# A change to a kernel

A Trainium2 kernel in Tile for eight cores. Each change is traced through the code before it is run; then its result is given, and at the end why.

## The inputs

From the reference program:

~~~python
D_MODEL = 1024
BATCH = 1
SEQ = 1024
DEPTH = 1
GRID_W = 64
CTX_LEN = 256
D_HY = D_MODEL // 4
D_HG = D_MODEL // 2
D_FN = D_MODEL // 4
D_MIX = D_HY + D_HG + D_FN
HY_ORDER = 2
HY_SHORT_CONV = 3
HY_BANDS = 16
HY_EMB_DIM = 1 + 2 * HY_BANDS
HY_FILTER_HIDDEN = 64
HY_DECAY_TARGET = 1e-2
HY_FAST_DECAY_PCT = 0.3
HY_SLOW_DECAY_PCT = 1.5
D_HY_PROJ = (HY_ORDER + 1) * D_HY
HG_HEAD_DIM = 128
HG_HEADS = D_HG // HG_HEAD_DIM
HG_CHUNK = 64
HG_PROJ = 5 * D_HG
FN_GROUPS = 4
FN_GROUP_DIM = D_FN // FN_GROUPS
D_PROJ = D_HY_PROJ + HG_PROJ + D_FN
N_EXPERTS = 16
N_GROUPS = 4
EXPERTS_PER_GROUP = N_EXPERTS // N_GROUPS
TOP_K = 2
D_EXPERT = 512
N_MOD = 6
RMS_EPS = 1e-6
POS_BASE = 10000.0
kernel_name = "hybrid_hyena_hgrn2_fnet_moe_dit"
~~~

The reference program's inputs, by name, type and shape, before any split over the cores:

~~~text
x: bfloat16 [1, 1024, 1024]
c: bfloat16 [1, 1024]
ctx: bfloat16 [1, 256, 1024]
c_ctx: bfloat16 [1024]
ada_w: bfloat16 [1, 1024, 6144]
ada_b: bfloat16 [1, 6144]
norm1_g: bfloat16 [1, 1024]
norm2_g: bfloat16 [1, 1024]
w_in: bfloat16 [1, 1024, 3584]
w_out: bfloat16 [1, 1024, 1024]
hy_conv_w: bfloat16 [1, 3, 768]
hy_conv_b: bfloat16 [1, 768]
hy_filt_w1: bfloat16 [1, 33, 64]
hy_filt_b1: bfloat16 [1, 64]
hy_filt_w2: bfloat16 [1, 64, 64]
hy_filt_b2: bfloat16 [1, 64]
hy_filt_w3: bfloat16 [1, 64, 1024]
hy_filt_freq: bfloat16 [1, 64]
hy_bias: bfloat16 [1, 2, 256]
hy_norm_g: bfloat16 [1, 256]
hg_lower_bounds: bfloat16 [1, 2, 512]
hg_norm_g: bfloat16 [1, 512]
fn_w: bfloat16 [1, 4, 64, 64]
fn_b: bfloat16 [1, 256]
fn_norm_g: bfloat16 [1, 256]
router_w: bfloat16 [1024, 16]
router_b: bfloat16 [16]
moe_w_gate: bfloat16 [1, 16, 1024, 512]
moe_w_up: bfloat16 [1, 16, 1024, 512]
moe_w_down: bfloat16 [1, 16, 512, 1024]
final_norm_g: bfloat16 [1024]
~~~

## The kernel

This version passes the check below. Parts that the changes do not touch are left out, as marked.

~~~python
import math
import numpy as np
import concourse.bass as bass
from concourse import mybir
F32 = mybir.dt.float32
BF = mybir.dt.bfloat16
I32 = mybir.dt.int32
U8 = mybir.dt.uint8
U32 = mybir.dt.uint32
AF = mybir.ActivationFunctionType
OP = mybir.AluOpType
AX = mybir.AxisListType
ALL = ("core_a", "core_b", "hbm")
GROUPS = [list(range(8))]
# ... lines 15 to 21 left out
def _tables():
# ... lines 23 to 36 left out
    t["rowsel"] = np.repeat((np.arange(2)[:, None] == (np.arange(128) // 64)[None]), 3, axis=0).astype(np.float32)
# ... lines 38 to 48 left out
    for i, sg in enumerate((1, -1)):
# ... lines 50 to 72 left out
    t["ident"] = eye.astype(np.float32)
    p = np.arange(128)
    t["iota"] = np.tile(np.arange(176, dtype=np.float32), (128, 1))
# ... lines 76 to 82 left out
    t["selw"] = zw
# ... lines 84 to 87 left out
    t["vals"] = va.reshape(128, 24)
# ... lines 89 to 92 left out
    t["pack2"] = np.concatenate([t["tri"], t["selw"], t["c64"], t["vals"]], 1)
# ... lines 94 to 96 left out
def kernel(tc, ins, outs):
# ... lines 98 to 108 left out
    from contextlib import ExitStack
    with ExitStack() as st:
        P = st.enter_context(tc.sbuf_pool(name="main", bufs=1))
        RS = st.enter_context(tc.sbuf_pool(name="rsq", bufs=2))
        PS = st.enter_context(tc.psum_pool(name="ps", bufs=8))
        stB = st.enter_context(ExitStack())
        B = stB.enter_context(tc.sbuf_pool(name="bmid", bufs=1))
        stE = stB.enter_context(ExitStack())
        E = stE.enter_context(tc.sbuf_pool(name="early", bufs=1))
        def ps(shape=(128, 512), dt=F32, name="ps"):
            return PS.tile(list(shape), dt, name=name, tag="ps")
        V, A, G, PE, DMA = nc.vector, nc.scalar, nc.gpsimd, nc.tensor, nc.sync
        negh = P.tile([128, 4], F32, name="negh")
        G.memset(negh[:], -0.5)
        def rsqrt(out, mean_sq, p=128, n=1):
            t = RS.tile([128, 4], F32, name="rq", bufs=4)
# ... lines 125 to 133 left out
        ident, jf, rowsel = pack1[:, 0, :], pack1[:, 1, :], pack1[0:6, 2, :]
# ... lines 135 to 146 left out
        G.dma_start(out=fw1[0:33], in_=ins["hy_filt_w1"][0])
        G.dma_start(out=fw1[33:66], in_=ins["hy_filt_w1"][0])
        fw2 = P.tile([64, 64], BF, name="fw2")
        G.dma_start(out=fw2[:], in_=ins["hy_filt_w2"][0])
        fbr = P.tile([3, 64], BF, name="fbr")
        G.dma_start(out=fbr[0:1], in_=ins["hy_filt_b1"][:, :])
        G.dma_start(out=fbr[1:2], in_=ins["hy_filt_b2"][:, :])
        G.dma_start(out=fbr[2:3], in_=ins["hy_filt_freq"][:, :])
        for i, row in enumerate((pid, rev)):
# ... lines 156 to 193 left out
        junk = P.tile([128, 1024], BF, name="junk")
# ... lines 195 to 213 left out
        def mlp_mm(i, n):
            pf = ps((64, 512))
            sl = slice(512 * n, 512 * n + 512)
            if i == 0:
                PE.matmul(pf[:], lhsT=fw1[:], rhs=zt[:, sl], start=True, stop=True)
            else:
                PE.matmul(pf[:], lhsT=w2f[:], rhs=h1[:, sl], start=True, stop=True)
            return pf
        def mlp_act(i, n, pf):
            fa, fk = fak[:, 0, :], fak[:, 1, :]
            V.tensor_scalar(out=fa, in0=pf[:], scalar1=fc[:, 5:6], scalar2=fc[:, 3 + i:4 + i], op0=OP.mult, op1=OP.add)
            V.tensor_scalar(out=fk, in0=fa, scalar1=RND, scalar2=None, op0=OP.add)
            V.scalar_tensor_tensor(out=fa, in0=fk, scalar=RND, in1=fa, op0=OP.subtract, op1=OP.subtract)
            A.activation((h1 if i == 0 else h2s)[:, 512 * n:512 * n + 512], fa, AF.Sin, scale=-TWO_PI)
        def mod_x(k, on_act=False):
            xk = xT[k // 4][:, :, k % 4, :]
            if on_act:
                A.activation(xk, xk, AF.Identity, scale=a1[:, k, 0:1], bias=mods[:, k, 0, 0:1])
# ... lines 232 to 234 left out
        with tc.manual_schedule(engines={ET.PE, ET.Activation, ET.DVE}):
# ... lines 236 to 238 left out
            for i, dst in enumerate((xf, xm_)):
                pp = ps((128, 512))
                PE.matmul(pp[:], lhsT=rowsel, rhs=rowt[i][:], start=True, stop=True)
                V.tensor_tensor(out=dst[:, 512:1024], in0=xbs[i][:, 512:1024], in1=poscol[:], op=OP.add)
                V.tensor_tensor(out=dst[:, 0:512], in0=xbs[i][:, 0:512], in1=pp[:], op=OP.add)
                A.activation(junk[:], dst[:], AF.Square, scale=1.0 / 32, accum_out=st1[:, i:i + 1])
            for c in range(2):
                A.activation(junk[:], cb[:, c, :], AF.Square, scale=1.0 / 32, accum_out=st1[:, 2 + c:3 + c])
            rsqrt(st1[:, 4:6], st1[:, 0:2], 128, 2)
            A.activation(xn[1][:], xm_[:], AF.Copy, scale=st1[:, 5:6])
# ... lines 249 to 253 left out
            PE.transpose(colp[:], rows[:], ident[0:30, 0:30])
# ... lines 255 to 258 left out
            V.tensor_tensor(out=mown[:], in0=pm[:], in1=cols[:, 24:26].unsqueeze(2).broadcast_to([128, 2, 2]), op=OP.add)
            with tc.collective(replica_groups=GROUPS, shared_outs=[mods[:]], sems=1, stream="m") as cc:
                inc = cc.remote_dma_broadcast_einops(mods[:], mown[:], remote_sem=cc.sems[0], repeat="R p j f -> S p R j f")
                cc.wait_inc(cc.sems[0], inc, acquire=[mods[:]])
            for i in range(2):
                pt = ps((128, 2, 512), BF)
                for d in range(2):
                    for k in range(4):
                        kk_ = 4 * i + k
                        PE.transpose(pt[:, d, 128 * k:128 * k + 128], xn[d][:, 128 * kk_:128 * kk_ + 128], (ident if d == 0 else jf))
                xv = xs[i][:].rearrange("p (h d) f -> p h d f", d=2)
                V.tensor_copy(xv[:, 0], pt[:])
                A.copy(xv[:, 3], pt[:])
                V.tensor_copy(xv[:, 1:3], xv[:, 0].unsqueeze(1).broadcast_to([128, 2, 2, 512]))
                with tc.collective(replica_groups=GROUPS, shared_outs=[xT[i][:]], sems=1, stream=f"x{i}") as cc:
                    inc = cc.remote_dma_broadcast_einops(xT[i][:].rearrange("p r k f -> p r (k f)"), xs[i][:], remote_sem=cc.sems[0], rearrange="R p S f -> S p R f")
                    cc.wait_inc(cc.sems[0], inc, acquire=[xT[i][:]])
            for c in range(2):
                A.activation(cn[:, c, :], cb[:, c, :], AF.Copy, scale=st1[:, 6 + c:7 + c])
            fp = ps((64, 3), BF)
            PE.transpose(fp[:], fbr[:], ident[0:3, 0:3])
# ... lines 280 to 292 left out
            for kk_ in range(8):
                src = ptc[kk_ // 4][:, kk_ % 4, :]
                if kk_ % 2:
                    A.activation(cT[:, kk_, :], src, AF.Identity, scale=a1[:, kk_, 1:2], bias=mods[:, kk_, 0, 1:2])
# ... lines 297 to 308 left out
        stE.close()
        W = stB.enter_context(tc.sbuf_pool(name="work", bufs=2, reuse_waits="tile"))
        fwd = [W.tile([128, 4, 1024], BF, name=f"fwd{i}", bufs=1) for i in range(2)]
        inv = [W.tile([128, 8, 512], BF, name=f"inv{i}", bufs=1) for i in range(2)]
        def XK(k, lo, n):
            return xT[k // 4][:, lo:lo + n, k % 4, :]
# ... lines 315 to 331 left out
        for i, nm in enumerate("ed"):
# ... lines 333 to 335 left out
        for i, nm in enumerate("ed"):
# ... lines 337 to 342 left out
        selw = pack2[:, 256:496]
        c64 = pack2[:, 496:752].rearrange("p (a c) -> p a c", a=2)
        fnw = P.tile([128, 2, 128], BF, name="fnw")
        G.memset(fnw[:], 0.0)
        for g in range(4):
            lo = 64 * (g % 2)
            DMA.dma_start(out=fnw[lo:lo + 64, g // 2, lo:lo + 64], in_=ins["fn_w"][0, g])
        fnb = P.tile([1, 256], BF, name="fnb")
        DMA.dma_start(out=fnb[:], in_=ins["fn_b"][:, :])
        wd = P.tile([128, 8, 1024], BF, name="wd")
        rw = P.tile([128, 8, 16], BF, name="rw")
        DMA.dma_start(out=rw[:], in_=ins["router_w"].rearrange("(k p) e -> p k e", p=128))
        rb = P.tile([128, 16], BF, name="rb")
        DMA.dma_start(out=rb[:], in_=ins["router_b"].rearrange("(o e) -> o e", o=1).broadcast_to([128, 16]))
        iota = P.tile([128, 176], F32, name="iota")
        DMA.dma_start(out=iota[:], in_=const("iota")[:])
        vals = P.tile([128, 8, 7], BF, name="vals")
        G.tensor_copy(vals[:, :, 0:3], pack2[:, 752:776].rearrange("p (a b) -> p a b", a=8))
        sto = P.tile([128, 8, 128], BF, name="sto")
        sth = P.tile([128, 8, 32], BF, name="sth")
        m0 = B.tile([128, 4, 128], BF, name="m0")
        G.memset(m0[:], 1.0)
        G.memset(m0[:, :, 0:1], 0.0)
        cmask = B.tile([128, 4, 128], U8, name="cmask")
        cmf = W.tile([128, 4, 128], F32, name="cmf", tag="f32", bufs=6)
        G.memset(cmf[:], 1.0)
        G.affine_select(out=cmf[:], in_=cmf[:], pattern=[[0, 4], [1, 128]], compare_op=OP.is_ge, fill=0.0, base=0, channel_multiplier=-1)
        G.tensor_copy(cmask[:], cmf[:])
        Amat = [B.tile([128, 4, 128], BF, name=f"Amat{i}") for i in range(2)]
        for a in Amat:
            G.memset(a[:], 0.0)
        kT = [B.tile([128, 4, 128], BF, name=f"kendT{i}") for i in range(3)]
        vJ = [B.tile([128, 4, 128], BF, name=f"vJ{i}") for i in range(3)]
        qe = [B.tile([128, 4, 128], BF, name=f"qe{i}") for i in range(3)]
# ... lines 377 to 380 left out
        def hgrn_f(idx, nch, is_ctx):
            N = 128 * nch
            pf = ps((128, 512))
            for k in range(8):
                PE.matmul(pf[:, 0:N], lhsT=win[:, k, 224:352], rhs=cT[:, k, :] if is_ctx else XK(k, 4 * idx, 4), start=(k == 0), stop=(k == 7))
            th = ths[idx] = W.tile([128, 512], F32, name="th", bufs=3)
            A.activation(th[:, 0:N], pf[:, 0:N], AF.Tanh, scale=0.5)
            kk = kks[idx] = W.tile([128, 512], BF, name="kk", bufs=3)
# ... lines 389 to 396 left out
        def hgrn_v(idx, nch, is_ctx):
# ... lines 398 to 402 left out
            (V.tensor_copy if idx == 1 else A.copy)(vJ[idx][:, 0:nch, :], pv[:, 0:nch, :])
# ... lines 404 to 406 left out
        def hgrn_log(idx):
            N = wide(idx)
            A.activation(ths[idx][:, 0:N], ths[idx][:, 0:N], AF.Ln, scale=0.5, bias=halfc[:])
        def hgrn_sum(idx):
            N = wide(idx)
            L = Ls[idx] = W.tile([128, 512], F32, name="L", tag="f32", bufs=6)
            V.tensor_tensor_scan(L[:, 0:N], m0[:, 0:N // 128, :].rearrange("p a b -> p (a b)"), ths[idx][:, 0:N], 0.0, OP.mult, OP.add)
            def dif(bs, ref, eng):
                D = W.tile([128, 512], F32, name=f"D{bs}", tag="f32", bufs=6)
                l3 = L[:, 0:N].rearrange("p (a b) -> p a b", b=bs)
                eng.tensor_tensor(out=D[:, 0:N].rearrange("p (a b) -> p a b", b=bs), in0=l3,
                                  in1=l3[:, :, ref:ref + 1].broadcast_to([128, N // bs, bs]), op=OP.subtract)
# ... lines 419 to 425 left out
        def hgrn_exp1(idx):
# ... lines 427 to 429 left out
            ke = kes[idx] = W.tile([128, 512], BF, name="ke", tag="bfx", bufs=5)
            A.activation(ke[:, 0:N], difs[idx, 128, 127][:, 0:N], AF.Exp, scale=-1.0)
# ... lines 432 to 434 left out
            kd = kds[idx] = W.tile([128, 512], BF, name="kd", tag="bfx", bufs=5)
            qd = qds[idx] = W.tile([128, 512], BF, name="qd", tag="bfx", bufs=5)
            D = difs[idx, 16, 7]
            A.activation(kd[:], D[:], AF.Exp, scale=-1.0)
# ... lines 439 to 441 left out
        def hgrn_exp2(idx):
            kk, qs = kks[idx], qss[idx]
            for h in (64, 16, 32):
# ... lines 445 to 448 left out
                A.activation(kh[:], Dv[:, :, 0:h], AF.Exp, scale=-1.0)
# ... lines 450 to 452 left out
            eq = W.tile([128, 512], BF, name="eq", tag="bfx", bufs=5)
            A.activation(eq[:], Ls[idx][:], AF.Exp)
            V.tensor_tensor(out=qe[idx][:].rearrange("p a b -> p (a b)"), in0=eq[:], in1=qs[:], op=OP.mult)
        def hgrn_mat(idx):
# ... lines 457 to 459 left out
            for c in range(nch):
                PE.transpose(pk[:, c, :], ke[:, 128 * c:128 * c + 128], ident)
            A.copy(kT[idx][:, 0:nch, :], pk[:, 0:nch, :])
# ... lines 463 to 476 left out
        def filt_time(n):
            pf = ps((128, 4, 128))
            for j in range(4):
                t0 = 128 * (4 * n + j)
                PE.matmul(pf[:, j, :], lhsT=h2s[:, t0:t0 + 128], rhs=fw3[:].rearrange("j o c -> j (o c)"), start=True, stop=True)
            V.tensor_tensor(out=hfb[:, 4 * n:4 * n + 4], in0=pf[:].rearrange("p k (o c) -> p k o c", o=4),
                            in1=decay[:, 4 * n:4 * n + 4, :].unsqueeze(2).broadcast_to([128, 4, 4, 32]), op=OP.mult)
# ... lines 484 to 487 left out
            ks = slice(4 * n, 4 * n + 4)
# ... lines 489 to 507 left out
        bc = [P.tile([128, 1024], BF, name="bc0"), P.tile([128, 1024], BF, name="bc1", tag="share0"), bc3a[:, 0, :], bc3a[:, 1, :]]
# ... lines 509 to 516 left out
        exh = P.tile([128, 8, 32], BF, name="exh")
        G.memset(zhy[:, :, 0:1], 0.0)
        G.tensor_copy(cwf[:], cwc[:])
        for k in range(3):
            G.tensor_scalar(out=dg[:, k, :], in0=ident[0:96, 0:96], scalar1=cwf[:, k:k + 1], scalar2=None, op0=OP.mult)
        def hyena_proj(n):
# ... lines 523 to 525 left out
            if n == 0:
                A.copy(zhy[:, 0, 1:513], pz[:])
                A.copy(zhy[:, 1, 513:514], pz[:, 511:512])
            else:
                A.copy(zhy[:, 1, 1:513], pz[:, ::-1])
                A.copy(zhy[:, 0, 513:514], pz[:, 0:1])
# ... lines 532 to 539 left out
        def fnet_own():
# ... lines 541 to 543 left out
            A.copy(zown[:], pz[:])
            with tc.collective(replica_groups=GROUPS, shared_outs=[zf[:]], sems=1, stream="z") as cc:
                inc = cc.remote_dma_broadcast_einops(zf[:], zown[:], remote_sem=cc.sems[0], repeat="R p f -> S p R f")
                cc.wait_inc(cc.sems[0], inc, acquire=[zf[:]])
# ... lines 548 to 552 left out
        def mods_own():
# ... lines 554 to 558 left out
            with tc.collective(replica_groups=GROUPS, shared_outs=[mods2[:]], sems=1, stream="n") as cc:
                inc = cc.remote_dma_broadcast_einops(mods2[:], mown2[:], remote_sem=cc.sems[0], repeat="R p j -> S p R j")
                cc.wait_inc(cc.sems[0], inc, acquire=[mods2[:]])
# ... lines 562 to 565 left out
        def mods_rows(m):
            for n in range(2):
                pb = ps((128, 512))
                for j in range(4):
                    PE.matmul(pb[:, 128 * j:128 * j + 128], lhsT=mc[:, m, 4 * n + j:4 * n + j + 1].broadcast_to([128, 128]), rhs=ident, start=True, stop=True)
                A.copy(bc[m][:, 512 * n:512 * n + 512], pb[:])
# ... lines 572 to 574 left out
        def fold_gates():
# ... lines 576 to 579 left out
            gmk = W.tile([128, 2, 2, 4, 32], BF, name="gmk", tag="bfx", bufs=5)
# ... lines 581 to 586 left out
        def spectra(n):
# ... lines 588 to 598 left out
            fs = slice(4 * n, 4 * n + 4)
            kk_ = []
            for i in range(2):
                k1 = W.tile([128, 4, 2, 64], F32, name=f"k{i}", tag="f32", bufs=6)
                V.tensor_tensor(out=k1[:], in0=sp_[i][:], in1=csa[:, 16 * i:16 * i + 16].rearrange("p (a k) -> p k a", a=2)[:, fs].unsqueeze(3).broadcast_to([128, 4, 2, 64]), op=OP.mult)
# ... lines 604 to 609 left out
        def conv(o):
# ... lines 611 to 618 left out
            Us = W.tile([128, 2, 8, 32], BF, name="Us", bufs=1)
            A.copy(Us[:], pU2[:])
            Y1 = W.tile([128, 2, 8, 32], BF, name="Y1", bufs=1)
            Y2 = W.tile([128, 2, 8, 32], BF, name="Y2", bufs=1)
# ... lines 623 to 626 left out
            yield "mid"
# ... lines 628 to 635 left out
            T1 = W.tile([128, 2, 4, 32], F32, name="T1", tag="f32", bufs=6)
            T2 = W.tile([128, 2, 4, 32], F32, name="T2", tag="f32", bufs=6)
            if o == 0:
                V.tensor_tensor(out=T1[:], in0=py[:], in1=gab[:, 0:1].broadcast_to([128, 2, 4, 32]), op=OP.mult)
                V.tensor_tensor(out=T2[:], in0=py[:, ::-1], in1=gab[:, 1:2].broadcast_to([128, 2, 4, 32]), op=OP.mult)
                V.tensor_tensor(out=vf[1][:], in0=T1[:], in1=T2[:], op=OP.add)
            else:
                V.tensor_tensor(out=T1[:], in0=py[:, 0:1].broadcast_to([128, 2, 4, 32]), in1=gsl[:, 0], op=OP.mult)
                V.tensor_tensor(out=T2[:], in0=py[:, 1:2].broadcast_to([128, 2, 4, 32]), in1=gsl[:, 1], op=OP.mult)
                V.tensor_tensor(out=sth[:, 0:4, :], in0=T1[:, 0], in1=T2[:, 0], op=OP.add)
                V.tensor_tensor(out=sth[:, 7:3:-1, :], in0=T1[:, 1], in1=T2[:, 1], op=OP.add)
            yield "end"
        Sbs = {}
        def hgrn_states(idx):
# ... lines 650 to 657 left out
            Sb = Sbs[idx] = W.tile([128, 4, 128], BF, name="Sb", bufs=1)
            Sx = W.tile([128, 4, 128], F32, name="Sx", tag="f32", bufs=6)
            A.copy(Sb[:, 0, :], Sst[:])
# ... lines 661 to 663 left out
            A.copy(Sb[:, 1:4, :], Sx[:, 1:4, :])
        def hgrn_out(idx):
# ... lines 666 to 669 left out
            for c in range(4):
                A.activation(sto[:, bass.ds(slot(4 * idx + c), 1), :].rearrange("p r f -> p (r f)"), po[:, c, :], AF.Copy, scale=128 ** -0.5)
        def heads_exchange():
            with tc.collective(replica_groups=GROUPS, shared_outs=[exo[:]], sems=1, stream="a") as cc:
                inc = cc.remote_dma_broadcast_einops(exo[:], sto[:], remote_sem=cc.sems[0], rearrange="R p S f -> S p R f")
                cc.wait_inc(cc.sems[0], inc, acquire=[exo[:]])
        yT = P.tile([128, 8, 128], BF, name="yT")
        def turn_mix(ks):
            pt = ps((128, 4, 128), BF)
            for j, k in enumerate(ks):
                PE.transpose(pt[:, j, :], ymix[:, 128 * k:128 * k + 128], ident)
            for j, k in enumerate(ks):
                if j % 2:
                    A.activation(yT[:, k, :], pt[:, j, :], AF.Copy, scale=cols[:, 16 + k:17 + k])
                else:
                    V.tensor_scalar(out=yT[:, k, :], in0=pt[:, j, :], scalar1=cols[:, 16 + k:17 + k], scalar2=None, op0=OP.mult)
        def own_heads():
            ov = exo[:].rearrange("p (h d) f -> p h d f", d=2)
            po = ps((128, 4, 128))
            PE.matmul(po[:], lhsT=ident, rhs=ov[:, :, 0, :], start=True, stop=False)
            PE.matmul(po[:], lhsT=jf, rhs=ov[:, :, 1, :], start=False, stop=True)
            for h in range(4):
                A.activation(junk[:, 0:128], po[:, h, :], AF.Square, scale=128 ** -0.5, accum_out=ss[:, 1 + h:2 + h])
# ... lines 693 to 696 left out
        def fnet():
            pf = ps((128, 2, 2, 128))
            for cs in range(2):
                for i in range(2):
                    PE.matmul(pf[:, cs, i, :], lhsT=c64[:, cs, :], rhs=fnw[:, i, :], start=True, stop=True)
            A.copy(fnm[:], pf[:])
# ... lines 703 to 706 left out
            A.copy(zab[:], pz[:])
        def fnet_out():
# ... lines 709 to 713 left out
            A.activation(junk[:, 0:256], pfn[:].rearrange("p a b -> p (a b)"), AF.Square, scale=1.0 / 16, accum_out=ss[:, 0:1])
            rsqrt(rs[:, 0:1], ss[:, 0:1], 128, 1)
            A.activation(ymix[:, 768:1024], pfn[:].rearrange("p a b -> p (a b)"), AF.Copy, scale=rs[:, 0:1])
        def load_down():
            A.copy(wd[:, 0, 0:1], zf[:, 0, 0:1])
            for t in range(2):
                DMA.dma_start(out=wd[64 * t:64 * t + 64], in_=ins["moe_w_down"][0].rearrange("(q t) j c -> t j q c", t=2)[t])
        with tc.manual_schedule(engines={ET.PE, ET.Activation, ET.DVE}):
# ... lines 722 to 770 left out
            for q in range(5):
                V.tensor_tensor(out=wd[:, q, :], in0=wd[:, q, :], in1=bc[3], op=OP.mult)
# ... lines 773 to 778 left out
            next(c1)
            next(c1)
            fnet_out()
            next(c1)
            next(c1)
            own_heads()
            mods_rows(0)
            turn_mix((6, 7))
            turn_mix((2, 3, 4, 5))
        with tc.collective(replica_groups=GROUPS, shared_outs=[exh[:]], sems=1, stream="b") as cc:
            inc = cc.remote_dma_broadcast_einops(exh[:], sth[:], remote_sem=cc.sems[0], rearrange="R p S f -> S p R f")
            cc.wait_inc(cc.sems[0], inc, acquire=[exh[:]])
        stB.close()
        Q = st.enter_context(tc.sbuf_pool(name="post", bufs=1, reuse_waits="tile"))
        wout = Q.tile([128, 8, 1024], BF, name="wout")
        DMA.dma_start(out=wout[:], in_=ins["w_out"][0].rearrange("(k p) c -> p k c", p=128))
        wgu = [Q.tile([128, 16, 8, 64], BF, name=f"wgu{i}") for i in range(2)]
        G.tensor_copy(wgu[0][0:1, 0, 0, 0:1], sto[0:1, 7, 0:1])
        G.tensor_copy(wgu[0][0:1, 0, 0, 0:1], sto[0:1, 0, 0:1])
# ... lines 798 to 803 stand in the diff
            x1b = Q.tile([128, 1024], BF, name="x1b")
            hs = [slice(512 * n, 512 * n + 512) for n in range(2)]
            phT = ps((128, 2, 128))
            for r in range(8):
                j = 32 * (r % 4)
                PE.matmul(phT[j:j + 32, r // 4, :], lhsT=exh[:, r, :], rhs=hflip[:], start=True, stop=True, tile_position=(0, j))
            ph = ps((128, 256))
            PE.matmul(ph[:], lhsT=hflip[:], rhs=exh[:].rearrange("p r f -> p (r f)"), start=True, stop=True)
            pw = [ps((128, 512)) for n in range(2)]
            for n in range(2):
                for k in (6, 7, 2, 3, 4, 5):
                    PE.matmul(pw[n][:], lhsT=yT[:, k, :], rhs=wout[:, k, hs[n]], start=(k == 6), stop=(k == 5))
            V.tensor_scalar(out=yT[:, 0, :], in0=phT[:, 0, :], scalar1=cols[:, 16:17], scalar2=None, op0=OP.mult)
            A.activation(yT[:, 1, :], phT[:, 1, :], AF.Copy, scale=cols[:, 17:18])
            A.activation(junk[:, 0:256], ph[:], AF.Square, scale=1.0 / 16, accum_out=ss[:, 5:6])
            rsqrt(rs[:, 5:6], ss[:, 5:6])
            for n in range(2):
                V.tensor_tensor(out=x1p[:, hs[n]], in0=pw[n][:], in1=bc[0][:, hs[n]], op=OP.mult)
                V.tensor_tensor(out=x1p[:, hs[n]], in0=x1p[:, hs[n]], in1=xf[:, hs[n]], op=OP.add)
# ... lines 823 to 825 left out
                    PE.matmul(pwh[n][:], lhsT=yT[:, k, :], rhs=wout[:, k, hs[n]], start=(k == 0), stop=(k == 1))
            mods_rows(1)
            mods_rows(2)
            x1g = x1p
            h2 = Q.tile([128, 1024], BF, name="h2")
            for n in range(2):
                V.scalar_tensor_tensor(out=x1[:, hs[n]], in0=pwh[n][:], scalar=rs[:, 5:6], in1=bc[0][:, hs[n]], op0=OP.mult, op1=OP.mult)
            for n in range(2):
                (V if n else G).tensor_tensor(out=x1[:, hs[n]], in0=x1[:, hs[n]], in1=x1p[:, hs[n]], op=OP.add)
                A.activation(junk[:, hs[n]], x1[:, hs[n]], AF.Square, scale=1.0 / 32, accum_out=ss[:, 6 + n:7 + n])
            for n in range(2):
                (V if n else G).tensor_tensor(out=x1g[:, hs[n]], in0=x1[:, hs[n]], in1=bc[1][:, hs[n]], op=OP.mult)
            V.tensor_tensor(out=ss[:, 6:7], in0=ss[:, 6:7], in1=ss[:, 7:8], op=OP.add)
            rsqrt(rs[:, 6:7], ss[:, 6:7])
# ... lines 840 to 859 stand in the diff
            R1 = lambda shape, dt, name: M.tile(list(shape), dt, name=name, bufs=1)
            g8 = R1((128, 8), F32, "g8")
            V.memset(g8[:], -1.0e30)
            nmx = R1((128, 1), F32, "nmx")
            V.tensor_reduce(out=nmx[:], in_=plg[:], axis=AX.X, op=OP.max, negate=True)
            ex16 = R1((128, 16), F32, "ex16")
            sm = R1((128, 4), F32, "sm")
            A.activation(ex16[:], plg[:], AF.Exp, bias=nmx[:], accum_out=sm[:, 0:1])
            V.reciprocal(sm[:, 1:2], sm[:, 0:1])
            sel = R1((128, 4, 4), F32, "sel")
            V.scalar_tensor_tensor(out=sel[:].rearrange("p a b -> p (a b)"), in0=ex16[:], scalar=sm[:, 1:2], in1=rb[:], op0=OP.mult, op1=OP.add)
            sv = sel[:].rearrange("p g (a b) -> p g a b", b=2)
            pmx = R1((128, 4, 2), F32, "pmx")
            prs = R1((128, 4, 3), F32, "prs")
# ... lines 874 to 876 left out
            V.tensor_reduce(out=g8[:, 0:4], in_=prs[:], axis=AX.X, op=OP.max)
            gm = R1((128, 8), F32, "gm")
            V.max(gm[:], g8[:])
            gix = R1((128, 8), U32, "gix")
            V.max_index(gix[:], gm[:], g8[:])
            rt = R1((128, 8), BF, "rt")
            V.tensor_tensor(out=rt[:, 0:4], in0=iota[:, 0:4], in1=gix[:, 0:1].broadcast_to([128, 4]), op=OP.is_equal)
            ms = R1((128, 4, 4), F32, "ms")
            gpen = R1((128, 4), F32, "gpen")
            V.tensor_scalar(out=gpen[:], in0=rt[:, 0:4], scalar1=-1.0, scalar2=1.0e30, op0=OP.add, op1=OP.mult)
            V.tensor_tensor(out=ms[:], in0=sel[:], in1=gpen[:].unsqueeze(2).broadcast_to([128, 4, 4]), op=OP.add)
            m8 = R1((128, 8), F32, "m8")
            V.max(m8[:], ms[:].rearrange("p a b -> p (a b)"))
            ix8 = R1((128, 8), U32, "ix8")
            V.max_index(ix8[:], m8[:], ms[:].rearrange("p a b -> p (a b)"))
            w2 = R1((128, 2, 16), F32, "w2")
            V.tensor_tensor(out=w2[:], in0=iota[:, 0:16].unsqueeze(1).broadcast_to([128, 2, 16]), in1=ix8[:, 0:2].unsqueeze(2).broadcast_to([128, 2, 16]), op=OP.is_equal)
            V.scalar_tensor_tensor(out=w2[:], in0=w2[:], scalar=1.0, in1=ex16[:].unsqueeze(1).broadcast_to([128, 2, 16]), op0=OP.mult, op1=OP.mult, accum_out=sm[:, 2:3])
            V.reciprocal(sm[:, 3:4], sm[:, 2:3])
# ... lines 896 to 909 stand in the diff
            prk = ps((128, 8, 4))
            PE.matmul(prk[:], lhsT=tri[:, 0, :], rhs=rtg[:, :, 0:4], start=True, stop=False)
            for d in range(1, 8):
                PE.matmul(prk[:, d:8, :], lhsT=tri[:, 1, :], rhs=rtg[:, 0:8 - d, 0:4], start=False, stop=(d == 7))
# ... lines 914 to 941 stand in the diff
            rr = R1((128, 7, NB), F32, "rr")
            V.tensor_copy(rr[:], pr7[:])
            gidx = R1((128, NB), I32, "gidx")
            V.tensor_tensor(out=gidx[:], in0=rr[:, 0, :], in1=rr[:, 1, :], op=OP.add)
            sidx = R1((128, NB), I32, "sidx")
            sid0 = R1((128, NB), F32, "sid0")
            V.tensor_scalar(out=sid0[:], in0=rr[:, 2, :], scalar1=-8192.0, scalar2=8192.0, op0=OP.mult, op1=OP.add)
            V.tensor_tensor(out=sidx[:], in0=sid0[:], in1=gidx[:], op=OP.add)
            gid = R1((1, NB, 3), F32, "gid")
            V.tensor_tensor(out=gid[:], in0=iota[0:1, 0:NB].unsqueeze(2).broadcast_to([1, NB, 3]), in1=cbk[0:1, 1:4].unsqueeze(1).broadcast_to([1, NB, 3]), op=OP.is_ge)
            gidi = R1((1, NB), I32, "gidi")
            with nc.allow_low_precision("small integers"):
# ... lines 954 to 960 stand in the diff
        xidx = R1((64, 4), I32, "xidx")
        for g, (lo, hi) in enumerate(BL):
            for b in range(lo, hi):
                q = 16 * (b - lo)
                DMA.dma_start(out=xidx[q:q + 16, g:g + 1], in_=gd[bass.ds(pid, 1), :, b:b + 1].rearrange("r s o -> (r s) o"), allow_slow_non_contiguous=True)
        ob, od, fall, gx = {}, {}, {}, {}
        fss = R1((128, 16), F32, "fss")
        hbs, hTs, hds, hdTs, grs, phs = {}, {}, {}, {}, {}, {}
        scat = []
        def gather(b):
            hbs[b] = M.tile([128, 1024], BF, name="hb", bufs=5)
            G.indirect_dma_start(out=hbs[b][:], out_offset=None, in_=h2all[:], in_offset=bass.IndirectOffsetOnAxis(ap=gidx[:, b:b + 1], axis=0))
        def turn(b):
            pt = ps((128, 8, 128), BF)
            hbv = hbs.pop(b)[:].rearrange("s (p k) -> s k p", k=8)
            for k in range(8):
                PE.transpose(pt[:, k, :], hbv[:, k, :], ident)
            hTs[b] = M.tile([128, 8, 128], BF, name="hT", bufs=3)
            V.tensor_copy(hTs[b][:], pt[:])
        def up(b):
            gr = grs[b] = PE.value_load(gidi[0:1, b:b + 1], min_val=0, max_val=3)
            pg = ps((128, 2, 4, 64))
            hT = hTs.pop(b)
            for i in range(2):
                for k in range(8):
                    PE.matmul(pg[:, i], lhsT=hT[:, k, :], rhs=wgu[i][:, bass.ds(gr * 4, 4), k, :], start=(k == 0), stop=(k == 7))
            sg = M.tile([128, 4, 64], BF, name="sg")
            A.activation(sg[:], pg[:, 0], AF.Silu)
            hd = hds[b] = M.tile([128, 4, 64], BF, name="hd")
            V.tensor_tensor(out=hd[:], in0=pg[:, 1], in1=rr[:, 3:7, b].unsqueeze(2).broadcast_to([128, 4, 64]), op=OP.mult)
            V.tensor_tensor(out=hd[:], in0=hd[:], in1=sg[:], op=OP.mult)
        def hturn(b):
            hd = hds.pop(b)
            ph = ps((128, 2, 128), BF)
            for i in range(2):
                PE.transpose(ph[:, i, :], hd[:, 2 * i:2 * i + 2, :].rearrange("p a b -> p (a b)"), ident)
            hdTs[b] = M.tile([128, 2, 128], BF, name="hdT")
            V.tensor_copy(hdTs[b][:], ph[:])
        def down(b):
# ... lines 1000 to 1006 stand in the diff
                po_ = ps((128, 512))
                for i in range(2):
                    PE.matmul(po_[:], lhsT=hdT[:, i, :], rhs=wd[:, bass.ds(gr * 2 + i, 1), sl].rearrange("p o c -> p (o c)"), start=(i == 0), stop=(i == 1))
                A.copy(ob[g][:, b - lo, sl], po_[:])
        def own(g):
# ... lines 1012 to 1041 stand in the diff
                V.tensor_scalar(out=s1, in0=s1, scalar1=EPS, scalar2=None, op0=OP.add)
# ... lines 1043 to 1055 stand in the diff
                                         in_=fall[g][:, b - BL[g][0], :], in_offset=None, bounds_check=1023, oob_is_err=False)
                for e in scat:
                    tc.declare_no_dep(d.ins, e.ins, reason="distinct rows")
                scat.append(d)
        with tc.manual_schedule(engines={ET.PE, ET.Activation, ET.DVE, ET.Pool}):
            for b in range(5):
                gather(b)
            turn(0)
            turn(1)
            up(0)
            for b in range(1, NB + 1):
                if b + 4 < NB:
                    gather(b + 4)
                if b + 1 < NB:
                    turn(b + 1)
# ... lines 1071 to 1105 stand in the diff
~~~

## The check

Each version is built for the chip and then run in the instruction-level simulator with its race detector on. The run must end, and the outputs must be finite and agree with the reference within bounds. A version can fail by a data race, a semaphore race, a deadlock, NaN or inf, wrong values, a read of memory that it has not written, or a refusal by the build. The simulator fills memory that was never written with NaN and refuses most reads of bytes that still belong to an earlier tile. Tile gives a tile its slot at its first write; tiles of one tag take their slots in the order in which the code first writes them, while other ready work may be reordered; a deadlock over slots is found when the kernel is built.

## Change 1, to the kernel above

~~~diff
--- before.py
+++ after.py
@@ -798,6 +798,11 @@
         DMA.dma_start(out=wgu[0][:], in_=ins["moe_w_gate"][0].rearrange("e (p k) c -> p e k c", k=8))
         G.tensor_copy(wgu[1][0:1, 0, 0, 0:1], sth[0:1, 7, 0:1])
         DMA.dma_start(out=wgu[1][:], in_=ins["moe_w_up"][0].rearrange("e (p k) c -> p e k c", k=8))
+        h2all = nc.dram_tensor("h2all", [1024, 1024], BF)
+        x1all = nc.dram_tensor("x1all", [1024, 1024], BF)
+        rtg = Q.tile([128, 8, 8], BF, name="rtg")
+        mid = st.enter_context(ExitStack())
+        cc = mid.enter_context(tc.collective(replica_groups=GROUPS, shared_outs=[h2all[:], x1all[:], rtg[:]], sems=3, stream="h"))
         with tc.manual_schedule(engines={ET.PE, ET.Activation, ET.DVE, ET.Pool}):
             x1 = Q.tile([128, 1024], F32, name="x1")
             x1p = Q.tile([128, 1024], F32, name="x1p")
@@ -840,20 +845,17 @@
             A.activation(rs[:, 7:8], onef[:, 0:1], AF.Exp)
             for n in range(2):
                 V.scalar_tensor_tensor(out=h2[:, hs[n]], in0=x1g[:, hs[n]], scalar=rs[:, 6:7], in1=bc[2][:, hs[n]], op0=OP.mult, op1=OP.add)
-            for q in range(5, 8):
-                V.tensor_tensor(out=wd[:, q, :], in0=wd[:, q, :], in1=bc[3], op=OP.mult)
             A.copy(x1b[:], x1[:])
         M = st.enter_context(tc.sbuf_pool(name="moe", bufs=2, reuse_waits="tile"))
         with tc.manual_schedule(engines={ET.Pool}):
-            h2all = nc.dram_tensor("h2all", [1024, 1024], BF)
-            with tc.collective(replica_groups=GROUPS, shared_outs=[h2all[:]], sems=1, stream="h") as cc:
-                inc = cc.remote_dma_broadcast_einops(h2all[:], h2[:], remote_sem=cc.sems[0], repeat="R p f -> S (R p) f")
-                cc.wait_inc(cc.sems[0], inc, acquire=[h2all[:]])
+            inc = cc.remote_dma_broadcast_einops(h2all[:], h2[:], remote_sem=cc.sems[0], repeat="R p f -> S (R p) f")
+            cc.wait_inc(cc.sems[0], inc, acquire=[h2all[:]])
             pt = ps((128, 8, 128), BF)
             for k in range(8):
                 PE.transpose(pt[:, k, :], h2[:, 128 * k:128 * k + 128], ident)
             h2T = M.tile([128, 8, 128], BF, name="h2T", bufs=1)
-            A.copy(h2T[:], pt[:])
+            A.copy(h2T[:, 0:4], pt[:, 0:4])
+            V.tensor_copy(h2T[:, 4:8], pt[:, 4:8])
             plg = ps((128, 16))
             for k in range(8):
                 PE.matmul(plg[:], lhsT=h2T[:, k, :], rhs=rw[:, k, :], start=(k == 0), stop=(k == 7))
@@ -896,14 +898,10 @@
             cr = R1((128, 4), F32, "cr")
             V.tensor_reduce(out=cr[:], in_=w2[:].rearrange("p i (g e) -> p e (i g)", e=4), axis=AX.X, op=OP.add)
             V.tensor_scalar(out=rt[:, 4:8], in0=cr[:], scalar1=sm[:, 3:4], scalar2=None, op0=OP.mult)
-            rtg = R1((128, 8, 8), BF, "rtg")
-            with tc.collective(replica_groups=GROUPS, shared_outs=[rtg[:]], sems=1, stream="r") as cc:
-                inc = cc.remote_dma_broadcast_einops(rtg[:], rt[:], remote_sem=cc.sems[0], repeat="R p f -> S p R f")
-                cc.wait_inc(cc.sems[0], inc, acquire=[rtg[:]])
-            x1all = nc.dram_tensor("x1all", [1024, 1024], BF)
-            with tc.collective(replica_groups=GROUPS, shared_outs=[x1all[:]], sems=1, stream="y") as cc:
-                inc = cc.remote_dma_broadcast_einops(x1all[:], x1b[:], remote_sem=cc.sems[0], repeat="R p f -> S (R p) f")
-                cc.wait_inc(cc.sems[0], inc, acquire=[x1all[:]])
+            inc = cc.remote_dma_broadcast_einops(rtg[:], rt[:], remote_sem=cc.sems[1], repeat="R p f -> S p R f")
+            cc.wait_inc(cc.sems[1], inc, acquire=[rtg[:]])
+            for q in range(5, 8):
+                V.tensor_tensor(out=wd[:, q, :], in0=wd[:, q, :], in1=bc[3], op=OP.mult)
             NB = 11
             cbk = R1((128, 5), F32, "cbk")
             G.memset(cbk[:, 0:1], 0.0)
@@ -914,28 +912,32 @@
             pn = ps((128, 4))
             for d in range(8):
                 PE.matmul(pn[:], lhsT=tri[:, 1, :], rhs=rtg[:, d, 0:4], start=(d == 0), stop=(d == 7))
-            V.tensor_copy(vals[:, :, 3:7], rtg[:, :, 4:8])
+            p4 = R1((128, 8, 4), F32, "p4")
+            V.tensor_tensor(out=p4[:], in0=prk[:], in1=rtg[:, :, 0:4], op=OP.mult)
+            pint = R1((128, 8), I32, "pint")
+            with nc.allow_low_precision("small integers"):
+                V.tensor_reduce(out=pint[:], in_=p4[:], axis=AX.X, op=OP.add)
+            mi_ = R1((128, 8), I32, "mi_")
+            V.tensor_scalar(out=mi_[:], in0=pint[:], scalar1=127, scalar2=None, op0=OP.bitwise_and)
+            Aoh = R1((128, 8, 128), BF, "Aoh")
+            G.tensor_tensor(out=Aoh[:], in0=iota[:, 0:128].unsqueeze(1).broadcast_to([128, 8, 128]), in1=mi_[:].unsqueeze(2).broadcast_to([128, 8, 128]), op=OP.is_equal)
+            qi_ = R1((128, 8), I32, "qi_")
+            V.tensor_scalar(out=qi_[:], in0=pint[:], scalar1=7, scalar2=None, op0=OP.arith_shift_right)
             nbm = R1((128, 4, 8), F32, "nbm")
             V.scalar_tensor_tensor(out=nbm[:], in0=iota[:, 0:8].unsqueeze(1).broadcast_to([128, 4, 8]), scalar=128.0, in1=pn[:].unsqueeze(2).broadcast_to([128, 4, 8]), op0=OP.mult, op1=OP.is_lt)
             nb = R1((128, 4), F32, "nb")
             V.tensor_reduce(out=nb[:], in_=nbm[:], axis=AX.X, op=OP.add)
             V.tensor_tensor_scan(cbk[:, 1:5], onef[:, 0:4], nb[:], 0.0, OP.mult, OP.add)
-            p4 = R1((128, 8, 4), F32, "p4")
-            V.scalar_tensor_tensor(out=p4[:], in0=cbk[:, 0:4].unsqueeze(1).broadcast_to([128, 8, 4]), scalar=128.0, in1=prk[:], op0=OP.mult, op1=OP.add)
-            V.tensor_tensor(out=p4[:], in0=p4[:], in1=rtg[:, :, 0:4], op=OP.mult)
-            pint = R1((128, 8), I32, "pint")
-            with nc.allow_low_precision("small integers"):
-                V.tensor_reduce(out=pint[:], in_=p4[:], axis=AX.X, op=OP.add)
-            mi_ = R1((128, 8), I32, "mi_")
-            V.tensor_scalar(out=mi_[:], in0=pint[:], scalar1=127, scalar2=None, op0=OP.bitwise_and)
-            qi_ = R1((128, 8), I32, "qi_")
-            V.tensor_scalar(out=qi_[:], in0=pint[:], scalar1=7, scalar2=None, op0=OP.arith_shift_right)
-            Aoh = R1((128, 8, 128), BF, "Aoh")
-            V.tensor_tensor(out=Aoh[:], in0=iota[:, 0:128].unsqueeze(1).broadcast_to([128, 8, 128]), in1=mi_[:].unsqueeze(2).broadcast_to([128, 8, 128]), op=OP.is_equal)
+            p4b = R1((128, 8, 4), F32, "p4b")
+            V.tensor_tensor(out=p4b[:], in0=cbk[:, 0:4].unsqueeze(1).broadcast_to([128, 8, 4]), in1=rtg[:, :, 0:4], op=OP.mult)
+            qb = R1((128, 8), F32, "qb")
+            V.tensor_reduce(out=qb[:], in_=p4b[:], axis=AX.X, op=OP.add)
+            V.tensor_tensor(out=qb[:], in0=qb[:], in1=qi_[:], op=OP.add)
             Boh = R1((128, 8, NB), BF, "Boh")
-            V.tensor_tensor(out=Boh[:], in0=iota[:, 0:NB].unsqueeze(1).broadcast_to([128, 8, NB]), in1=qi_[:].unsqueeze(2).broadcast_to([128, 8, NB]), op=OP.is_equal)
+            V.tensor_tensor(out=Boh[:], in0=iota[:, 0:NB].unsqueeze(1).broadcast_to([128, 8, NB]), in1=qb[:].unsqueeze(2).broadcast_to([128, 8, NB]), op=OP.is_equal)
+            V.tensor_copy(vals[:, :, 3:7], rtg[:, :, 4:8])
             Rv = R1((128, 8, 7, NB), BF, "Rv")
-            G.tensor_tensor(out=Rv[:], in0=Boh[:].unsqueeze(2).broadcast_to([128, 8, 7, NB]), in1=vals[:].unsqueeze(3).broadcast_to([128, 8, 7, NB]), op=OP.mult)
+            V.tensor_tensor(out=Rv[:], in0=Boh[:].unsqueeze(2).broadcast_to([128, 8, 7, NB]), in1=vals[:].unsqueeze(3).broadcast_to([128, 8, 7, NB]), op=OP.mult)
             pr7 = ps((128, 7, NB))
             for d in range(8):
                 PE.matmul(pr7[:], lhsT=Aoh[:, d, :], rhs=Rv[:, d], start=(d == 0), stop=(d == 7))
@@ -954,7 +956,7 @@
                 V.tensor_reduce(out=gidi[:], in_=gid[:], axis=AX.X, op=OP.add)
         gfin = Q.tile([128, 1024], BF, name="gfin")
         DMA.dma_start(out=gfin[:], in_=ins["final_norm_g"].rearrange("(o e) -> o e", o=1).broadcast_to([128, 1024]))
-        BL = ((0, 4), (4, 8), (8, 10), (10, 11))
+        BL = ((0, 4), (4, 7), (7, 9), (9, 11))
         grp = {b: g for g, (lo, hi) in enumerate(BL) for b in range(lo, hi)}
         gd = nc.dram_tensor("gidx_all", [8, 16, NB], I32)
         DMA.dma_start(out=gd[:].rearrange("r s b -> (r s) b"), in_=gidx[:])
@@ -1000,7 +1002,7 @@
             g = grp[b]
             lo, hi = BL[g]
             if b == lo:
-                ob[g] = M.tile([128, hi - lo, 1024], BF, name="ob")
+                ob[g] = M.tile([128, hi - lo, 1024], BF, name=f"ob{g % 2}", bufs=1)
             hdT, gr = hdTs.pop(b), grs.pop(b)
             for n in range(2):
                 sl = slice(512 * n, 512 * n + 512)
@@ -1012,30 +1014,56 @@
             n = 16 * (BL[g][1] - BL[g][0])
             gx[g] = M.tile([64, 1024], BF, name="gx", bufs=3)
             G.indirect_dma_start(out=gx[g][0:n], out_offset=None, in_=x1all[:], in_offset=bass.IndirectOffsetOnAxis(ap=xidx[0:n, g:g + 1], axis=0))
+        late = st.enter_context(ExitStack())
+        def open_late():
+            for g in (1, 2, 3):
+                fall[g] = M.tile([128, BL[g][1] - BL[g][0], 1024], BF, name=("fall0", "fall1", "fall0", "fall3")[g], bufs=1)
+            for g in (2, 3):
+                od[g] = M.tile([128, 2, 1024], BF, name=f"od{g % 2 * g}", bufs=1)
+            cc = late.enter_context(tc.collective(replica_groups=GROUPS, shared_outs=[t[:] for t in (fall[1], fall[2], fall[3], od[2], od[3])], sems=5, stream="z"))
+            for key, sem in zip((("f", 1), ("o", 2), ("f", 2), ("o", 3), ("f", 3)), cc.sems):
+                late_cc[key] = (cc, sem)
+        late_cc = {}
         def send(g):
             lo, hi = BL[g]
-            od[g] = M.tile([128, hi - lo, 1024], BF, name="od")
-            with tc.collective(replica_groups=GROUPS, shared_outs=[od[g][:]], sems=1, stream=f"o{g}") as cc:
-                inc = cc.remote_dma_broadcast_einops(od[g][:], ob[g][:], remote_sem=cc.sems[0], rearrange="R (S s) b f -> S (R s) b f")
-                cc.wait_inc(cc.sems[0], inc, acquire=[od[g][:]])
+            if g < 2:
+                od[g] = M.tile([128, hi - lo, 1024], BF, name=f"od{g}", bufs=1)
+                with tc.collective(replica_groups=GROUPS, shared_outs=[od[g][:]], sems=1, stream=f"o{g}") as cc:
+                    inc = cc.remote_dma_broadcast_einops(od[g][:], ob[g][:], remote_sem=cc.sems[0], rearrange="R (S s) b f -> S (R s) b f")
+                    cc.wait_inc(cc.sems[0], inc, acquire=[od[g][:]])
+            else:
+                cc, sem = late_cc["o", g]
+                dst = od[g][:]
+                inc = cc.remote_dma_broadcast_einops(dst, ob[g][:], remote_sem=sem, rearrange="R (S s) b f -> S (R s) b f")
+                cc.wait_inc(sem, inc, acquire=[dst])
         pfs = {}
         def total(g):
             lo, hi = BL[g]
             n = 16 * (hi - lo)
             pfs[g] = [ps((128, 512)) for h in range(2)]
+            hsl = [slice(512 * h, 512 * h + 512) for h in range(2)]
+            own_x = lambda h: PE.matmul(pfs[g][h][0:n], lhsT=ident[0:n, 0:n], rhs=gx[g][0:n, hsl[h]], start=True, stop=False)
+            if g == 3:
+                own_x(0)
+                own_x(1)
             for h in range(2):
                 pf = pfs[g][h]
-                sl = slice(512 * h, 512 * h + 512)
-                PE.matmul(pf[0:n], lhsT=ident[0:n, 0:n], rhs=gx[g][0:n, sl], start=True, stop=False)
+                if g < 3:
+                    own_x(h)
                 for b in range(hi - lo):
                     o = 112 - 16 * b
-                    PE.matmul(pf[0:n], lhsT=selw[:, o:o + n], rhs=od[g][:, b, sl], start=False, stop=(b == hi - lo - 1))
-                A.activation(junk[0:n, sl], pf[0:n], AF.Square, scale=1.0 / 32, accum_out=fss[0:n, 3 * g + h:3 * g + h + 1])
+                    PE.matmul(pf[0:n], lhsT=selw[:, o:o + n], rhs=od[g][:, b, hsl[h]], start=False, stop=(b == hi - lo - 1))
+                A.activation(junk[0:n, hsl[h]], pf[0:n], AF.Square, scale=1.0 / 32, accum_out=fss[0:n, 3 * g + h:3 * g + h + 1])
         def norm(g):
             lo, hi = BL[g]
             n = 16 * (hi - lo)
             s0, s1, r = (fss[0:n, 3 * g + i:3 * g + i + 1] for i in range(3))
-            if g == 0:
+            pg = x1p if g % 2 else x1
+            for h, pf in enumerate(pfs[g]):
+                sl = slice(512 * h, 512 * h + 512)
+                V.tensor_tensor(out=pg[0:n, sl], in0=pf[0:n], in1=gfin[0:n, sl], op=OP.mult)
+            pfs.pop(g)
+            if g < 2:
                 V.tensor_tensor(out=s0, in0=s0, in1=s1, op=OP.add)
                 rsqrt(r, s0, n, 1)
             else:
@@ -1043,13 +1071,21 @@
                 A.activation(s0, s0, AF.Sqrt, bias=s1)
                 V.reciprocal(r, s0)
             fo = M.tile([n, 1024], BF, name="fo", tag="fo")
-            for h, pf in enumerate(pfs.pop(g)):
-                sl = slice(512 * h, 512 * h + 512)
-                V.scalar_tensor_tensor(out=fo[:, sl], in0=pf[0:n], scalar=r, in1=gfin[0:n, sl], op0=OP.mult, op1=OP.mult)
-            fall[g] = M.tile([128, hi - lo, 1024], BF, name="fall")
-            with tc.collective(replica_groups=GROUPS, shared_outs=[fall[g][:]], sems=1, stream=f"f{g}") as cc:
-                inc = cc.remote_dma_broadcast_einops(fall[g][:], fo[:], remote_sem=cc.sems[0], repeat="R (b s) f -> S (R s) b f", sizes={"s": 16})
-                cc.wait_inc(cc.sems[0], inc, acquire=[fall[g][:]])
+            if g < 2:
+                V.tensor_scalar(out=fo[:], in0=pg[0:n, :], scalar1=r, scalar2=None, op0=OP.mult)
+            else:
+                V.tensor_scalar(out=fo[:, 0:608], in0=pg[0:n, 0:608], scalar1=r, scalar2=None, op0=OP.mult)
+                A.activation(fo[:, 608:1024], pg[0:n, 608:1024], AF.Copy, scale=r)
+            if g < 1:
+                fall[g] = M.tile([128, hi - lo, 1024], BF, name="fall0", bufs=1)
+                with tc.collective(replica_groups=GROUPS, shared_outs=[fall[g][:]], sems=1, stream=f"f{g}") as cc:
+                    inc = cc.remote_dma_broadcast_einops(fall[g][:], fo[:], remote_sem=cc.sems[0], repeat="R (b s) f -> S (R s) b f", sizes={"s": 16})
+                    cc.wait_inc(cc.sems[0], inc, acquire=[fall[g][:]])
+            else:
+                cc, sem = late_cc["f", g]
+                dst = fall[g][:]
+                inc = cc.remote_dma_broadcast_einops(dst, fo[:], remote_sem=sem, repeat="R (b s) f -> S (R s) b f", sizes={"s": 16})
+                cc.wait_inc(sem, inc, acquire=[dst])
         def scatter(g, lo=0, hi=NB):
             for b in range(max(lo, BL[g][0]), min(hi, BL[g][1])):
                 d = G.indirect_dma_start(out=outs[0][0], out_offset=bass.IndirectOffsetOnAxis(ap=sidx[:, b:b + 1], axis=0),
@@ -1071,35 +1107,41 @@
                 hturn(b - 1)
                 if b < NB:
                     up(b)
-                if b == 7:
-                    norm(0)
+                if b == 6:
+                    total(0)
+                if b == 9:
+                    total(1)
                 down(b - 1)
                 if b == 2:
+                    inc = cc.remote_dma_broadcast_einops(x1all[:], x1b[:], remote_sem=cc.sems[2], repeat="R p f -> S (R p) f")
+                    cc.wait_inc(cc.sems[2], inc, acquire=[x1all[:]])
+                    mid.close()
+                if b == 4:
                     own(0)
                     own(1)
                 if b == 4:
                     own(2)
                     send(0)
+                if b == 6:
+                    norm(0)
+                    own(3)
                 if b == 7:
-                    own(3)
-                if b == 6:
-                    total(0)
+                    send(1)
                 if b == 8:
-                    send(1)
+                    scatter(0)
+                    open_late()
                 if b == 9:
-                    scatter(0)
+                    send(2)
+                    norm(1)
                 if b == 10:
                     A.activation(fss[0:1, 12:13], onef[0:1, 0:1], AF.Sqrt)
-                    send(2)
-                    total(1)
                 if b == 11:
-                    norm(1)
+                    scatter(1)
                     send(3)
             total(2)
-            scatter(1, 4, 6)
             norm(2)
             total(3)
-            scatter(1, 6, 8)
             norm(3)
             scatter(2)
             scatter(3)
+        late.close()
~~~

### Trace

1. The hunks in order.
 - Post block: `h2all`, `x1all` and `rtg` (now in `Q`) become shared outputs of one collective `mid`, with 3 semaphores.
 - The `wd` product for q = 5..7 moves after the `rtg` exchange. `h2T` is evacuated by ACT and DVE halves. `x1all` leaves the routing block.
 - Routing: `p4`, `pint`, `mi_`, `Aoh` (now on Pool) and `qi_` come before the scan into `cbk`; `p4b` and `qb` are new; `Rv` moves to DVE.
 - `BL` becomes (0,4),(4,7),(7,9),(9,11). `ob` gets tags `ob0`/`ob1` with bufs=1.
 - `open_late`, `send`, `total`, `norm`: tags `od0`, `od1`, `od3`, `fall0`, `fall1`, `fall3`, one late collective with 5 semaphores, and `x1`/`x1p` as scratch.
 - Main loop: new places for `total`, `own`, `norm`, `send` and `scatter`.

2. Semaphores of `mid`. `h2all` uses `cc.sems[0]`, `rtg` uses `cc.sems[1]`, `x1all` uses `cc.sems[2]`. Each has one broadcast and one `wait_inc`. Could a wait be met by another transfer's increments? No two transfers share an index. Could `cc` be rebound before b == 2? The remaining `as cc` uses after `mid` lie inside `send` and `norm`, and `open_late` assigns its own; all are function locals. The name at b == 2 is still `mid`'s, and `mid.close()` follows its last wait.

3. Who writes `x1all` before `own` reads it? The broadcast and `acquire=[x1all[:]]` stand at b == 2; `own(0)`, `own(1)` and `own(2)` stand at b == 4, `own(3)` at b == 6. `x1b` was written by `A.copy(x1b[:], x1[:])` in the first block. `h2all` is acquired before the first `gather`, and `rtg` before `prk`. Closed.

4. `wd` for q = 5..7. The first reader is `down(0)` at b == 1, in a later block, and the product is traced before it in the same tile, so the read-after-write is tracked. The remaining factor `bc[3]` was already read in the earlier q = 0..4 product. Nothing printed between the old and new position writes `bc[3]` or `wd`; part of the region between is left out.

5. `h2T`. `pt` is 8·128·2 = 2048 bytes, one bank. ACT reads `pt[:, 0:4]` and DVE reads `pt[:, 4:8]`. The Trainium skill's PSUM page makes two engines on one bank and quadrant a collision, reads included. Are the two reads ordered? Tile serializes a same-bank pair of two engines within a tensor, so no collision forms. The halves of `h2T` cover all eight columns read by `plg`.

6. Routing arithmetic. Before, p = 128c + r, with slot p & 127 and block p >> 7, where c is `cbk` for the chosen group and r the rank. Now `pint` = r, `mi_` = r & 127, `qi_` = r >> 7, and `qb` = c + (r >> 7). For c = 3, r = 130: the old form gives 514, slot 2, block 4; the new one gives slot 2, block 3 + 1 = 4. Equal.
 `cbk[:, 0:1]` is written by `G.memset(cbk[:, 0:1], 0.0)` and 1:5 by the scan, both ahead of `p4b`. The integer reduction into `pint` stays under `allow_low_precision`; the `qb` reduction writes F32.

7. Operands. `p4` takes one PSUM input, `prk`, and one SBUF input, which keeps to the limit of one PSUM tensor input for VectorE. `Aoh` on Pool reads `iota` (F32) and `mi_` (I32), both SBUF, and writes SBUF, so Pool does not touch PSUM. Values up to 127 are exact in fp32 and bf16. Whether the builder takes `is_equal` with those mixed dtypes on Pool is not stated by the Trainium skill; this is left as a risk. `Rv` on DVE has two SBUF inputs, both starting at partition 0.

8. Space in `M`. Old: `ob`, `od`, `fall` with two slots of 4·1024·2 = 8192 bytes each, 49152. New: `ob` 8192 + 6144, `od` 8192 + 6144 + 4096, `fall` the same, which is 14336 + 18432 + 18432 = 51200. Growth is 2048 bytes, plus 128 for `p4b` and 32 for `qb`; `rtg` only changes pool. The total cannot be formed from the printed lines.

9. The `ob` slots. `down(b - 1)` runs in trip b. Group 0 fills at b = 1..4 and `send(0)` is at b == 4 after `down(3)`. Group 1 fills at 5..7, `send(1)` at 7. Group 2 fills `ob0` from b == 8, after `send(0)`. Group 3 fills `ob1` at 10 and 11, after `send(1)` at 7; `send(3)` follows `down(10)` at 11. Could a one-slot tag wait on a later release? Each old tile's last reader is written before the new tile's first write, so no cycle.

10. Late tags. `("fall0", "fall1", "fall0", "fall3")[g]` gives fall1, fall0, fall3 for g = 1, 2, 3. `f"od{g % 2 * g}"` gives od0 for 2 and od3 for 3. `fall[2]` needs `fall[0]` gone: `scatter(0)` stands just before `open_late()` at b == 8. `od[2]` needs `od[0]` gone: its readers are in `total(0)` at b == 6. Shapes fit: a slot sized for 4 blocks holds 2.
 Could one core's late transfer land in a peer's `fall0` while that peer still scatters? The destination is a shared output of the late collective, whose tiles take their slots after those releases; the peer's readiness is the collective's business, as for every other shared output.

11. Late semaphores. The five keys are f1, o2, f2, o3, f3, zipped with five semaphores, each sent once and waited once. The first use is `send(2)` at b == 9, after `open_late()` at 8, so `late_cc` is filled. The stream name "z" was also used by `fnet_own`, whose collective was closed by its `with`. What a reused name does inside the builder is not printed; no overlapping lifetime appears.

12. Cross-core order. The Pool sequence, the gathers aside, is x1all (2), own 0–2 and send 0 (4), norm 0 and own 3 (6), send 1 (7), scatter 0 and open_late (8), send 2 and norm 1 (9), scatter 1 and send 3 (11), then norm 2, norm 3 and the scatters. Does any wait need a later instruction? `total(0)` at b == 6 needs `od[0]`, sent at 4. `total(1)` at 9 needs `od[1]`, sent at 7. `scatter(1)` needs `norm(1)`'s broadcast at 9. `total(3)` needs `send(3)` at 11. Every producer precedes, identically on all cores.

13. `gx` has three slots. `own(0..2)` take them at b == 4. `own(3)` at b == 6 needs `gx[0]` released; `total(0)` is called earlier in the same trip, before `down(5)`. No deadlock. The new heights are 64, 48, 32, 32, matching `xidx` rows and `gx[g][0:n]`. For `selw`, b = 2 in group 1 gives o = 80 and columns 80:128 of 240, in range.

14. PSUM. `total(0)` holds two of eight banks through `down(5)`, which takes two more, until `norm(0)` in the same trip. `total(1)` is likewise drained at b == 9. For g = 3 both `own_x` starts precede the rest, but `pfs[3][0]` and `pfs[3][1]` are separate tiles in separate banks, so one `start` does not clear the other's bits.

15. `norm`. `pg` is `x1` for even g and `x1p` for odd g. Could the overwrite destroy something needed? The last printed reader of `x1` is the `x1b` copy, and `x1p`, alias `x1g`, ends at the `h2` product; both are before the loop. `x1p` for g = 3 follows the scaled read for g = 1. `fo` columns 0:608 and 608:1024 cover 1024. Scaling by gain and then by r equals the old product. For g < 2 the `rsqrt` path is used; for g ≥ 2 the Sqrt path, with `s0`, `s1` and `r` in columns up to 11 and the dummy in 12.

16. Weighing. No ordering, slot, semaphore or arithmetic fault follows from the printed lines. The riskiest access is the remote write into reused `fall0`, closed by `scatter(0)` standing before `open_late()`. The remaining exposure is build-side: 2208 bytes of growth and the Pool comparison. The forecast is that the version passes.

Verdict before the run: it passes the check (chance of passing: 72 in 100).

### Result

The version was refused by the build.

~~~text
AssertionError: tensor_tensor on nc.gpsimd: is_equal with in0 dt.float32, in1 dt.int32 and out dt.bfloat16 has no Pool-engine datapath: with a floating-point out the Pool engine runs only pow, or add, subtract and mult on floating-point inputs (neuron-cc: NCC_IBIR766 "the Pool engine only supports pow/add/subtract/mult for float TensorTensor", or NCC_IXCG966 / NCC_IXCG083 when in0 is a 32- or 64-bit integer); use nc.vector.tensor_tensor
~~~

## Trying a fix

Step 7 found this line and left it as a risk: the message names `is_equal` on `nc.gpsimd` with in0 float32 (`iota`), in1 int32 (`mi_`) and out bfloat16 (`Aoh`), the only Pool comparison the change adds. `Aoh` has to be computed on VectorE, where it stood before.

~~~diff
--- before.py
+++ after.py
@@ -921,5 +921,5 @@
             V.tensor_scalar(out=mi_[:], in0=pint[:], scalar1=127, scalar2=None, op0=OP.bitwise_and)
             Aoh = R1((128, 8, 128), BF, "Aoh")
-            G.tensor_tensor(out=Aoh[:], in0=iota[:, 0:128].unsqueeze(1).broadcast_to([128, 8, 128]), in1=mi_[:].unsqueeze(2).broadcast_to([128, 8, 128]), op=OP.is_equal)
+            V.tensor_tensor(out=Aoh[:], in0=iota[:, 0:128].unsqueeze(1).broadcast_to([128, 8, 128]), in1=mi_[:].unsqueeze(2).broadcast_to([128, 8, 128]), op=OP.is_equal)
             qi_ = R1((128, 8), I32, "qi_")
             V.tensor_scalar(out=qi_[:], in0=pint[:], scalar1=7, scalar2=None, op0=OP.arith_shift_right)
~~~

The patched line equals the comparison that passed on VectorE before the change, so the refusal is gone. `Rv` stays on VectorE, and its multiply has no integer input. The patch adds no tile. A second fault may be hidden behind the first: 51200 bytes against 49152 in pool `M`, the long-lived collectives `mid` and late, or the order of slot releases around `open_late`. These keep the chance moderate. Chance of passing: 66 in 100.

The patched version passed the check.

The run confirms that moving `Aoh` to VectorE removes the refusal; the patched version was not run on a chip. The patch cures the fault for the check. It gives up the Pool placement of this one compare; the rest of the change stays. The forecast's "51200 bytes against 49152 in pool `M`" counts `ob`, `od` and `fall` alone, not the whole pool. No other printed place needs mending.

## Why change 1 failed

The deciding rule comes from the message: with a floating-point output, a Pool `tensor_tensor` runs only pow, or add, subtract and mult on floating-point inputs. A comparison is none of these, whatever its operands hold. Before the change the same compare was a `V.tensor_tensor`, outside that rule, and the Pool multiply for `Rv` took two bf16 tiles, which the rule allows.

On a chip. The build refuses this version, so no program exists and nothing reaches a chip.

The trace in hindsight. Step 7 reached the exact line but settled only memory, PSUM access and exactness, and left open whether the builder takes that comparison on Pool. Step 16 then weighed the open question as a pass.

The engine letter had changed from V to G on an otherwise identical compare. The other lines printed as Pool `tensor_tensor` showed only add, or mult on floats; every other printed `is_equal`, `is_lt` or `is_ge` through `tensor_tensor` or `scalar_tensor_tensor` stood on V. That contrast pointed to the operation, though the exact rule is printed only in the message. The patched version passed, so the rest of step 16's weighing held for the check.

Step 5's opening of the PSUM question was sound. Step 12 treated the waits as a Pool sequence; `cc.wait_inc` by default only declares a count, and later accesses of the acquired buffers wait. Step 8's difference recounts to 2048 bytes.

To carry over. When a change moves an elementwise instruction from DVE to Pool, check the operation together with the input and output dtypes against what Pool runs: a `tensor_tensor` comparison into a floating-point tile is refused by the build.
